# A change to a kernel

A Trainium2 kernel in Tile. Each change is traced through the code before it is run; then its result is given, and at the end why.

## The inputs

From the reference program:

~~~python
D_MODEL = 1024
BATCH = 1
SEQ = 512
DEPTH = 2
GRID_W = 64
CTX_LEN = 256
N_MIXERS = 2
N_HEADS = 8
KV_HEADS = 2
GROUP = N_HEADS // KV_HEADS
HEAD_DIM = D_MODEL // N_HEADS
Q_DIM = N_HEADS * HEAD_DIM
KV_DIM = KV_HEADS * HEAD_DIM
AXIS_DIM = HEAD_DIM // 2
AXIS_PAIRS = AXIS_DIM // 2
ROPE_THETA = 10000.0
Q_BLOCK = 128
ATTN_SCALE = 1.0 / math.sqrt(HEAD_DIM)
POOL_WINDOWS = (2, 4, 8, 16)
POOL_GROUPS = len(POOL_WINDOWS)
POOL_CH = D_MODEL // POOL_GROUPS
D_FF = 2816
CONV_W = 3
N_MOD = 6
EPS = 1e-6
kernel_name = "hybrid_attn_pool_convffn_diffusion_trunk"
_drawn_inputs = setup_inputs
def setup_inputs(seed: int = 0) -> dict:
    key = jax.random.key(seed)
    ks = jax.random.split(key, 32)
    f32 = jnp.float32
    n_attn = (DEPTH + N_MIXERS - 1) // N_MIXERS
    n_pool = DEPTH // N_MIXERS
    nrm = lambda k, shape, s: jax.random.normal(k, shape, f32) * s
    gain = lambda k, shape: 1.0 + 0.05 * jax.random.normal(k, shape, f32)
    return {
        "x": nrm(ks[0], (BATCH, SEQ, D_MODEL), 1.0),
        "c": nrm(ks[1], (BATCH, D_MODEL), 1.0),
        "ctx": nrm(ks[2], (BATCH, CTX_LEN, D_MODEL), 1.0),
        "c_ctx": nrm(ks[3], (D_MODEL,), 1.0),
        "w_mod": nrm(ks[4], (DEPTH, D_MODEL, N_MOD * D_MODEL), 0.5 * D_MODEL ** -0.5),
        "b_mod": nrm(ks[5], (DEPTH, N_MOD * D_MODEL), 0.02),
        "g_pre_mix": gain(ks[6], (DEPTH, D_MODEL)),
        "g_post_mix": gain(ks[7], (DEPTH, D_MODEL)),
        "g_pre_ffn": gain(ks[8], (DEPTH, D_MODEL)),
        "g_post_ffn": gain(ks[9], (DEPTH, D_MODEL)),
        "w_qkv": nrm(ks[10], (n_attn, D_MODEL, Q_DIM + 2 * KV_DIM), D_MODEL ** -0.5),
        "g_q": gain(ks[11], (n_attn, HEAD_DIM)),
        "g_k": gain(ks[12], (n_attn, HEAD_DIM)),
        "w_o": nrm(ks[13], (n_attn, Q_DIM, D_MODEL), Q_DIM ** -0.5),
        "w_pool": nrm(ks[14], (n_pool, POOL_GROUPS, POOL_CH, POOL_CH), POOL_CH ** -0.5),
        "b_pool": nrm(ks[15], (n_pool, POOL_GROUPS, POOL_CH), 0.02),
        "pool_scale": gain(ks[16], (n_pool, D_MODEL)),
        "w_up": nrm(ks[17], (DEPTH, D_MODEL, 2 * D_FF), D_MODEL ** -0.5),
        "conv_w": nrm(ks[18], (DEPTH, CONV_W, D_FF), CONV_W ** -0.5),
        "conv_b": nrm(ks[19], (DEPTH, D_FF), 0.02),
        "w_down": nrm(ks[20], (DEPTH, D_FF, D_MODEL), D_FF ** -0.5),
    }
def setup_inputs(seed=0):
    import zlib
    import numpy as np
    out = dict(_drawn_inputs(seed))
    spreads = {}
    factors = {'g_pre_mix': 3.556,
     'g_post_mix': 2.795,
     'g_post_ffn': 2.804,
     'g_q': 8.0,
     'g_k': 8.0,
     'b_pool': 8.0,
     'pool_scale': 4.211,
     'conv_b': 8.0}
    for name, (base, spread) in spreads.items():
        noise = np.random.default_rng([zlib.crc32(name.encode()), seed]).standard_normal(out[name].shape)
        drawn = base * np.exp(spread * noise) if base else spread * noise
        out[name] = __import__('jax').numpy.asarray(drawn.astype(out[name].dtype))
    for name, factor in factors.items():
        out[name] = (out[name] * factor).astype(out[name].dtype)
    return out
~~~

## The kernel

This version passes the check below.

~~~python
import math
from contextlib import ExitStack
import numpy as np
import concourse.bass as bass
import concourse.tile as tile
from concourse import mybir
from concourse._compat import with_exitstack
from concourse.masks import make_identity
F32 = mybir.dt.float32
F32R = mybir.dt.float32r
AF = mybir.ActivationFunctionType
ALU = mybir.AluOpType
AX = mybir.AxisListType
P = 128
D = 1024
SEQ = 512
CTX = 256
KT = D // P
TT = SEQ // P
CT = CTX // P
H = 8
KV = 2
GRP = H // KV
HD = 128
NK = SEQ + CTX
NKT = NK // P
DFF = 2816
FT = DFF // P
GRID_W = 64
THETA = 10000.0
EPS = 1e-6
SCALE = 1.0 / math.sqrt(HD)
WINDOWS = (2, 4, 8, 16)
HALO = 8
BW = 3 * P + 2 * HALO
NSLOT = 64
@with_exitstack
def trunk(ctx: ExitStack, tc: tile.TileContext, a, out: bass.AP):
    nc = tc.nc
    V, S, G, T = nc.vector, nc.scalar, nc.gpsimd, nc.tensor
    const = ctx.enter_context(tc.tile_pool(name="const", bufs=1))
    wp = ctx.enter_context(tc.tile_pool(name="wp", bufs=5))
    work = ctx.enter_context(tc.tile_pool(name="work", bufs=4))
    small = ctx.enter_context(tc.tile_pool(name="small", bufs=4))
    dram = ctx.enter_context(tc.tile_pool(name="dram", bufs=2, space=bass.MemoryType.DRAM))
    def psum_pool(name):
        return tc.tile_pool(name=name, bufs=1, space=bass.MemoryType.PSUM, reuse_waits="tile")
    banks = ExitStack()
    psum = banks.enter_context(psum_pool("psum0"))
    bank_ = [psum.tile([P, 512], F32, name=f"b{i}") for i in range(8)]
    def bank(i):
        return bank_[i]
    base = nc.bump_sbuf(NSLOT * 2048)[0]
    def place(name, i, shape, dt=F32R):
        return nc.alloc_sbuf_tensor_at(name, [P, *shape], dt, offset=base + int(i * 2048)).ap()
    def slots(name, i, n, dt=F32R):
        return place(name, i, (n, 512), dt)
    def flat(z):
        return z.rearrange("p a b -> p (a b)")
    def rows(name, i, n=2, dt=F32):
        return flat(slots(name, i, n, dt))
    def F(z):
        return z.bitcast(F32)
    ident = const.tile([P, P], F32, name="ident")
    make_identity(nc, ident)
    mhalf = const.tile([P, 8], F32, name="mhalf")
    G.memset(mhalf, -0.5)
    ones = const.tile([33, P], F32R, name="ones")
    one32 = slots("one32", 16, 1, F32)[:33, 0, :P]
    V.memset(one32, 1.0)
    V.tensor_copy(ones, one32)
    gcols = const.tile([P, 4, 2, KT], F32, name="gcols")
    bmod = const.tile([P, 2, 6, KT], F32, name="bmod")
    convc = const.tile([P, 2, FT, 4], F32, name="convc")
    mods = const.tile([P, 2, 6, KT], F32, name="mods")
    cmods = const.tile([P, 2, KT], F32, name="cmods")
    Acol = const.tile([P, 2, 2, KT], F32, name="Acol")
    Acx = const.tile([P, KT], F32, name="Acx")
    Gcol = const.tile([P, 2, 2, KT], F32, name="Gcol")
    scrow = rows("scrow", 60)
    Grow = const.tile([P, D], F32, name="Grow")
    cvt = slots("cvt", 62, 2, F32)
    h32 = const.tile([P, KT, P], F32, name="h32")
    x = [const.tile([P, D], F32, name=f"x{t}") for t in range(TT)]
    def mm3(ps, lhs, rhs, first, last):
        (lh, ll), (rh, rl) = lhs, rhs
        T.matmul(ps, lh, rh, start=first, stop=False)
        T.matmul(ps, lh, rl, start=False, stop=False)
        T.matmul(ps, ll, rh, start=False, stop=last)
    def split(hi, lo, src):
        S.copy(hi, src)
        V.tensor_sub(lo, src, F(hi))
    def load_raw(src):
        raw = wp.tile([P, 1024], F32, tag="raw", name="raw", bufs=2)
        nc.sync.dma_start(out=raw, in_=src)
        return raw
    def load_w(src, n, dst=None):
        raw = load_raw(src)
        if dst is None:
            hi = wp.tile([P, 1024], F32R, tag="whi", name="whi")
            lo = wp.tile([P, 1024], F32R, tag="wlo", name="wlo")
        else:
            hi, lo = dst
        split(hi, lo, raw)
        return tuple(z.rearrange("p (a b) -> p a b", a=n) for z in (hi, lo))
    def row_tile(name):
        return work.tile([P, D], F32, tag="row", name=name)
    def power(v, n):
        r = small.tile([P, 4], F32, tag="rr", name="rr")
        G.tensor_tensor(r[:, :n], v, mhalf[:, :n], op=ALU.pow)
        return r[:, :n]
    def rstd(ss, n, dim):
        v = small.tile([P, 4], F32, tag="rv", name="rv")
        V.tensor_scalar(v[:, :n], ss, 1.0 / dim, EPS, op0=ALU.mult, op1=ALU.add)
        return power(v[:, :n], n)
    HALVES = (slice(0, 512), slice(512, D))
    def rstd_halves(halves, junk):
        ss = small.tile([P, 2], F32, tag="ss2", name="ss2")
        v = small.tile([P, 2], F32, tag="rv2", name="rv2")
        for c in range(2):
            S.activation(junk[:, HALVES[c]], halves[c], AF.Square, accum_out=ss[:, c:c + 1])
        V.tensor_scalar(v[:, 0:1], ss[:, 0:1], 1.0 / D, EPS, op0=ALU.mult, op1=ALU.add)
        V.tensor_scalar(v[:, 1:2], ss[:, 1:2], 1.0 / D, v[:, 0:1], op0=ALU.mult, op1=ALU.add)
        return power(v[:, 1:2], 1)
    def rstd_row(src, junk):
        ss = small.tile([P, 1], F32, tag="ss", name="ss")
        S.activation(junk, src, AF.Square, accum_out=ss)
        return rstd(ss, 1, D)
    mjunk = rows("mjunk", 50)
    mraw = [None]
    def mod_chunk(i, v, j):
        raw = row_tile("mraw") if mraw[0] is None else mraw[0]
        nc.sync.dma_start(out=raw, in_=a["w_mod"][i, v, j])
        bias = bmod[:, i, v, j:j + 1]
        V.tensor_tensor_reduce(raw, raw, scrow, 1.0, bias, ALU.mult, ALU.add, mods[:, i, v, j:j + 1])
    def mod_vector(i, v, then=None):
        def last():
            mod_chunk(i, v, KT - 1)
            if then is not None:
                then()
        return [lambda j=j: mod_chunk(i, v, j) for j in range(KT - 1)] + [last]
    def gain_col(i, n):
        V.scalar_tensor_tensor(Acol[:, i, n, :], mods[:, i, 3 * n + 1, :], 1.0, gcols[:, n, i, :],
                               op0=ALU.add, op1=ALU.mult)
    def gate_col(i, n):
        V.tensor_mul(Gcol[:, i, n, :], mods[:, i, 3 * n + 2, :], gcols[:, 2 + n, i, :])
    def to_row(dst, col):
        d = dram.tile([KT, P], F32, tag="bounce", name="bounce")
        nc.sync.dma_start(out=d.rearrange("j p -> p j"), in_=col)
        nc.sync.dma_start(out=dst, in_=d.rearrange("j p -> (j p)").unsqueeze(0).broadcast_to([P, D]))
    bg = []
    def background(n):
        for _ in range(min(n, len(bg))):
            bg.pop(0)()
    hT = slots("hT", 0, 2 * KT)
    def h_ops(sl):
        return [(hT[:, k, sl], hT[:, KT + k, sl]) for k in range(KT)]
    def halves(z):
        return [z[:, c] for c in HALVES]
    def pre_norm(t, pair, xn, A, Bc):
        r = rstd_halves(halves(x[t]), xn)
        ps = [z.rearrange("p (j s) -> p j s", s=P) for z in pair]
        sl = slice(t * P, (t + 1) * P)
        for c in range(2):
            V.tensor_scalar(xn[:, HALVES[c]], x[t][:, HALVES[c]], r, None, op0=ALU.mult)
            for j in range(4):
                f = 4 * c + j
                T.transpose(ps[c][:, j, :], xn[:, f * P:(f + 1) * P], ident)
        for c in range(2):
            for j in range(4):
                f = 4 * c + j
                if c == 0:
                    V.tensor_scalar(h32[:, f, :], ps[c][:, j, :], A[:, f:f + 1], Bc[:, f:f + 1],
                                    op0=ALU.mult, op1=ALU.add)
                else:
                    S.activation(h32[:, f, :], ps[c][:, j, :], AF.Identity, bias=Bc[:, f:f + 1], scale=A[:, f:f + 1])
        for c in range(2):
            k = slice(4 * c, 4 * c + 4)
            split(hT[:, k, sl], hT[:, KT + 4 * c:KT + 4 * c + 4, sl], h32[:, k, :])
    def post_norm(y, junk, Gt, t):
        r = rstd_halves(y, junk)
        for c in range(2):
            V.scalar_tensor_tensor(y[c], y[c], r, Gt[:, HALVES[c]], op0=ALU.mult, op1=ALU.mult)
            V.tensor_add(x[t][:, HALVES[c]], x[t][:, HALVES[c]], y[c])
    def out_proj(tiles, order, lhs, src, nk, done, each, last=4):
        nb = nk // 2
        def block(t, c, kk, w):
            for k2 in range(2):
                k = 2 * kk + k2
                mm3(B2[t][c], lhs(k, t), (w[0][:, k2, :], w[1][:, k2, :]), k == 0, k == nk - 1)
        tail = []
        for c in range(2):
            for kk in range(nb):
                w = load_w(src(c, kk), 2)
                if c == 1 and kk >= nb - last:
                    tail.append((kk, w))
                else:
                    for t in (order if c == 0 and kk == 0 else tiles):
                        block(t, c, kk, w)
                each(c, kk)
        for t in tiles:
            for kk, w in tail:
                block(t, 1, kk, w)
            done(t)
    crow = row_tile("crow")
    nc.sync.dma_start(out=crow, in_=a["c"][0].broadcast_to([P, D]))
    S.activation(scrow, crow, AF.Silu)
    nc.sync.dma_start(out=bmod, in_=a["b_mod"])
    nc.sync.dma_start(out=gcols, in_=a["gcols"])
    cscrow = rows("cscrow", 48)
    mraws = [rows(f"mraw{n}", 54 + 2 * n) for n in range(3)]
    first = [(v, j) for j in range(KT) for v in range(2)]
    def first_load():
        n = len(KT * [0]) * 2 - len(first)
        v, j = first.pop(0)
        raw = mraws[n % 3]
        nc.sync.dma_start(out=raw, in_=a["w_mod"][0, v, j])
        bias = bmod[:, 0, v, j:j + 1]
        V.tensor_tensor_reduce(mjunk, raw, cscrow, 1.0, bias, ALU.mult, ALU.add, cmods[:, v, j:j + 1])
        V.tensor_tensor_reduce(raw, raw, scrow, 1.0, bias, ALU.mult, ALU.add, mods[:, 0, v, j:j + 1])
    ccrow = row_tile("ccrow")
    nc.sync.dma_start(out=ccrow, in_=a["c"][1].broadcast_to([P, D]))
    S.activation(cscrow, ccrow, AF.Silu)
    first_load()
    xnT = []
    for n in range(CT + TT):
        xn = rows(f"xn{n}", 16 + 2 * n)
        if n < CT:
            src = row_tile("cx")
            nc.sync.dma_start(out=src, in_=a["ctx"][n * P:(n + 1) * P, :])
        else:
            src = x[n - CT]
            nc.sync.dma_start(out=src, in_=a["x"][(n - CT) * P:(n - CT + 1) * P, :])
        r = rstd_row(src, xn)
        S.activation(xn, src, AF.Copy, scale=r)
        xnT.append(xn)
        if n % 2 == 1:
            first_load()
    cTs = [(slots(f"cT{n}", 44 + 2 * n, 2), slots(f"c32{n}", 52 + n, 1, F32)[:, 0, :CTX]) for n in range(2)]
    hh32 = h32.rearrange("p (n a) b -> p n (a b)", n=2)
    wkv = []
    for j in range(KT):
        while first and first[0][1] <= j:
            first_load()
        js = slice(j, j + 1)
        V.scalar_tensor_tensor(Acol[:, 0, 0, js], mods[:, 0, 1, js], 1.0, gcols[:, 0, 0, js], op0=ALU.add, op1=ALU.mult)
        V.scalar_tensor_tensor(Acx[:, js], cmods[:, 1, js], 1.0, gcols[:, 0, 0, js], op0=ALU.add, op1=ALU.mult)
        if j % 2 == 0:
            i = 28 + 2 * j
            wkv.append(load_w(a["w_qkv"][2, j // 2], 2, (rows(f"wkvh{j}", i, dt=F32R), rows(f"wkvl{j}", i + 2, dt=F32R))))
        f = slice(j * P, (j + 1) * P)
        for n in range(CT + TT):
            tp = bank(7)[:, n * P:(n + 1) * P] if n < CT else bank(6)[:, (n - CT) * P:(n - CT + 1) * P]
            T.transpose(tp, xnT[n][:, f], ident)
        cT, c32 = cTs[j % 2]
        h1 = hh32[:, j % 2, :]
        S.activation(h1, bank(6), AF.Identity, bias=mods[:, 0, 0, js], scale=Acol[:, 0, 0, js])
        S.activation(c32, bank(7)[:, :CTX], AF.Identity, bias=cmods[:, 0, js], scale=Acx[:, js])
        split(hT[:, j, :], hT[:, KT + j, :], h1)
        split(cT[:, 0, :CTX], cT[:, 1, :CTX], c32)
        w = (wkv[j // 2][0][:, j % 2, :], wkv[j // 2][1][:, j % 2, :])
        for n in range(CT + TT):
            if n < CT:
                lhs = [cT[:, z, n * P:(n + 1) * P] for z in range(2)]
            else:
                lhs = h_ops(slice((n - CT) * P, (n - CT + 1) * P))[j]
            mm3(bank(n), lhs, w, j == 0, j == KT - 1)
    rope = slots("rope", 44, 2, F32).rearrange("p c (t d) -> p c t d", d=HD)
    gqk = row_tile("gqk")
    ropeg = [slots(f"ropeg{n}", 56 + 2 * n, 2, F32).rearrange("p c (t d) -> p c t d", d=HD) for n in range(2)]
    def fold_rope():
        nc.sync.dma_start(out=rope, in_=a["rope"])
        nc.sync.dma_start(out=gqk[:, :HD], in_=a["g_q"].broadcast_to([P, HD]))
        nc.sync.dma_start(out=gqk[:, HD:2 * HD], in_=a["g_k"].broadcast_to([P, HD]))
        nc.sync.dma_start(out=convc, in_=a["conv"])
        for n in (1, 0):
            gv = gqk[:, n * HD:(n + 1) * HD]
            V.tensor_mul(ropeg[n][:, 0], rope[:, 0], gv.unsqueeze(1).broadcast_to([P, TT, HD]))
            for ax in range(2):
                for hf in range(2):
                    d0, d1 = ax * 64 + hf * 32, ax * 64 + (1 - hf) * 32
                    V.tensor_mul(ropeg[n][:, 1, :, d0:d0 + 32], rope[:, 1, :, d0:d0 + 32],
                                 gv[:, d1:d1 + 32].unsqueeze(1).broadcast_to([P, TT, 32]))
    def rotate(src, n, t, nh, t1, t2):
        cos, sin = ropeg[n][:, 0, t], ropeg[n][:, 1, t]
        V.tensor_mul(t1.rearrange("p (h d) -> p h d", d=HD), src.rearrange("p (h d) -> p h d", d=HD),
                     cos.unsqueeze(1).broadcast_to([P, nh, HD]))
        s4 = src.rearrange("p (y f d) -> p y f d", f=2, d=32)
        o4 = t2.rearrange("p (y f d) -> p y f d", f=2, d=32)
        r4 = sin.rearrange("p (x f d) -> p x f d", f=2, d=32)
        for hf in range(2):
            V.tensor_mul(o4[:, :, hf, :].rearrange("p (h x) d -> p h x d", x=2),
                         s4[:, :, 1 - hf, :].rearrange("p (h x) d -> p h x d", x=2),
                         r4[:, :, hf, :].unsqueeze(1).broadcast_to([P, nh, 2, 32]))
        V.tensor_add(t1, t1, t2)
    kvg = [place(f"kv{g}", 16 + 6 * g, (4, NK)) for g in range(KV)]
    kT = [[kvg[g][:, z, :] for z in range(2)] for g in range(KV)]
    vT = [[kvg[g][:, 2 + z, :].rearrange("p (n d) -> p n d", d=HD) for z in range(2)] for g in range(KV)]
    def do_kv(n):
        ps = bank(n)
        k = ps[:, :KV * HD]
        ssk = small.tile([P, 4], F32, tag="ssk", name="ssk")
        row = row_tile("kn")
        t1, t2, kn = (row[:, i * 256:(i + 1) * 256] for i in range(3))
        for h in range(KV):
            S.activation(kn[:, h * HD:(h + 1) * HD], k[:, h * HD:(h + 1) * HD], AF.Square, accum_out=ssk[:, h:h + 1])
        r = rstd(ssk[:, :KV], KV, HD)
        vi = TT + n if n < CT else n - CT
        for g in range(KV):
            split(vT[g][0][:, vi, :], vT[g][1][:, vi, :], ps[:, (KV + g) * HD:(KV + g + 1) * HD])
        if n < CT:
            for h in range(KV):
                V.scalar_tensor_tensor(kn[:, h * HD:(h + 1) * HD], k[:, h * HD:(h + 1) * HD], r[:, h:h + 1],
                                       gqk[:, HD:2 * HD], op0=ALU.mult, op1=ALU.mult)
        else:
            rotate(k, 1, n - CT, KV, t1, t2)
            for h in range(KV):
                S.activation(kn[:, h * HD:(h + 1) * HD], t1[:, h * HD:(h + 1) * HD], AF.Copy, scale=r[:, h:h + 1])
        for g in range(KV):
            T.transpose(ps[:, g * P:(g + 1) * P], kn[:, g * HD:(g + 1) * HD], ident)
        for g in range(KV):
            split(kT[g][0][:, vi * P:(vi + 1) * P], kT[g][1][:, vi * P:(vi + 1) * P], ps[:, g * P:(g + 1) * P])
    qT = [[slots(f"qT{c}{z}", 28 + 8 * c + 4 * z, 4) for z in range(2)] for c in range(KV)]
    pT = [[place(f"pT{n}{z}", 44 + 6 * n + 3 * z, (NKT, 256)) for z in range(2)] for n in range(2)]
    def q_mm(c, t, ps, ws, ks):
        for k in ks:
            hi, lo = ws[k // 2]
            mm3(ps, h_ops(slice(t * P, (t + 1) * P))[k], (hi[:, k % 2, :], lo[:, k % 2, :]), k == 0, k == KT - 1)
    def q_done(c, t, ps):
        ssq = small.tile([P, 4], F32, tag="ssq", name="ssq")
        row = row_tile("qr")
        t1, t2 = row[:, :512], row[:, 512:]
        for h in range(4):
            S.activation(t2[:, h * HD:(h + 1) * HD], ps[:, h * HD:(h + 1) * HD], AF.Square, accum_out=ssq[:, h:h + 1])
        r = rstd(ssq, 4, HD)
        rs = small.tile([P, 4], F32, tag="rs", name="rs")
        V.tensor_scalar(rs, r, SCALE, None, op0=ALU.mult)
        rotate(ps, 0, t, 4, t1, t2)
        for h in range(4):
            S.activation(t1[:, h * HD:(h + 1) * HD], t1[:, h * HD:(h + 1) * HD], AF.Copy, scale=rs[:, h:h + 1])
        for h in range(4):
            T.transpose(ps[:, h * P:(h + 1) * P], t1[:, h * HD:(h + 1) * HD], ident)
        hi, lo = (z[:, :, t * P:(t + 1) * P] for z in qT[c])
        split(hi, lo, ps.rearrange("p (h s) -> p h s", h=4))
    fold_rope()
    wq = [load_w(a["w_qkv"][0, kk], 2) for kk in range(4)]
    qbank = [6, 7, 6, 7]
    for t in range(TT):
        q_mm(0, t, bank(qbank[t]), wq, range(KT))
        if t == 0:
            for n in range(CT + TT):
                do_kv(n)
        q_done(0, t, bank(qbank[t]))
    mraw[0] = rows("mraw", 62)
    bg += mod_vector(0, 2, lambda: (gate_col(0, 0), to_row(Grow, Gcol[:, 0, 0, :])))
    bg += mod_vector(0, 3) + mod_vector(0, 4, lambda: gain_col(0, 1))
    banks.close()
    psum = banks.enter_context(psum_pool("psum1"))
    sc_ps = [psum.tile([P, 1024], F32, name=f"sc{i}") for i in range(2)]
    tp_ps = [psum.tile([P, 512], F32, name=f"tp{i}") for i in range(2)]
    inner = ExitStack()
    psum = inner.enter_context(psum_pool("psum1q"))
    q1_ps = [psum.tile([P, 512], F32, name=f"q1{i}") for i in range(2)]
    heads = [(g, t, hh) for g in range(KV) for t in range(TT) for hh in range(GRP)]
    p_of = {}
    tp_n = [0]
    def tp_next():
        tp_n[0] += 1
        return tp_ps[tp_n[0] % 2]
    def scores(i):
        g, t, hh = heads[i]
        ps = sc_ps[i % 2]
        ql = tuple(z[:, hh, t * P:(t + 1) * P] for z in qT[g])
        for sl in (slice(0, SEQ), slice(SEQ, NK)):
            mm3(ps[:, sl], ql, [z[:, sl] for z in kT[g]], True, True)
        nm = small.tile([P, 1], F32, tag="nm", name="nm")
        V.tensor_reduce(nm, ps[:, :NK], axis=AX.X, op=ALU.max, negate=True)
        p = row_tile("p")[:, :NK]
        sm = small.tile([P, 1], F32, tag="sm", name="sm")
        S.activation(p, ps[:, :NK], AF.Exp, bias=nm, accum_out=sm)
        ri = small.tile([P, 1], F32, tag="ri", name="ri")
        V.reciprocal(ri, sm)
        S.activation(p, p, AF.Copy, scale=ri)
        p_of[i] = p
    def values(i):
        g, t, hh = heads[i]
        p = p_of.pop(i)
        pt = pT[hh // 2]
        for n in range(2):
            tp = tp_next()[:, :3 * P]
            for kt in range(3):
                T.transpose(tp[:, kt * P:(kt + 1) * P], p[:, (3 * n + kt) * P:(3 * n + kt + 1) * P], ident)
            hi, lo = (z[:, 3 * n:3 * n + 3, (hh % 2) * P:(hh % 2 + 1) * P] for z in pt)
            split(hi, lo, tp.rearrange("p (k s) -> p k s", k=3))
        if hh % 2 == 0:
            return
        po = tp_next()[:, :256]
        for kt in range(NKT):
            mm3(po, [z[:, kt, :] for z in vT[g]], [z[:, kt, :] for z in pt], kt == 0, kt == NKT - 1)
        hi, lo = (z[:, hh - 1:hh + 1, t * P:(t + 1) * P] for z in qT[g])
        split(hi, lo, po.rearrange("p (h s) -> p h s", h=2))
    wo_dst = [None] * 5 + [(rows("wo5h", 56, dt=F32R), rows("wo5l", 58, dt=F32R)),
                           (rows("wo6h", 16, dt=F32R), rows("wo6l", 18, dt=F32R)),
                           (rows("wo7h", 20, dt=F32R), rows("wo7l", 62, dt=F32R))]
    wo, fill = [], []
    def wo_block(t, n, y_ps):
        c, kk = n // 4, n % 4
        hi, lo = wo[n]
        for k2 in range(2):
            k = 2 * kk + k2
            lhs = [z[:, k % 4, t * P:(t + 1) * P] for z in qT[k // 4]]
            mm3(y_ps[c], lhs, (hi[:, k2, :], lo[:, k2, :]), k == 0, k == KT - 1)
        if n == 7:
            row = row_tile("mixrow")
            post_norm(y_ps, row, Grow, t)
            pre_norm(t, y_ps, row, Acol[:, 0, 1], mods[:, 0, 3])
    DEPTH = 2
    for i in range(len(heads) + DEPTH):
        if i == len(heads) // 2 + DEPTH:
            inner.close()
            psum = inner.enter_context(psum_pool("psum1y"))
            y_ps = [psum.tile([P, 512], F32, name=f"y{c}") for c in range(2)]
        if i < len(heads):
            scores(i)
            g, t, hh = heads[i]
            if g == 0:
                if i == 0:
                    wq = [load_w(a["w_qkv"][1, kk], 2) for kk in range(4)]
                q_mm(1, t, q1_ps[t % 2], wq, range(2 * hh, 2 * hh + 2))
                if hh == GRP - 1:
                    q_done(1, t, q1_ps[t % 2])
                background(1 + i % 2)
            elif len(wo) < 8:
                for _ in range(2):
                    n = len(wo)
                    wo.append(load_w(a["w_o"][n // 4, n % 4], 2, wo_dst[n]))
        for _ in range(min(2, len(fill))):
            fill.pop(0)(y_ps)
        if i >= DEPTH:
            values(i - DEPTH)
            g, t, hh = heads[i - DEPTH]
            if g == 1 and hh == GRP - 1:
                fill += [lambda y, t=t, n=n: wo_block(t, n, y) for n in range(8)]
    inner.close()
    banks.close()
    psum = banks.enter_context(psum_pool("psum2"))
    B2 = [[psum.tile([P, 512], F32, name=f"b{i}{c}") for c in range(2)] for i in range(4)]
    for f in fill:
        f(B2[2])
    def up(i, aT, per_pair, early=2):
        def mm(ps, w, sl):
            hs = h_ops(sl)
            for n in range(2):
                for k in range(KT):
                    mm3(ps[n][:, sl], (w[n][0][:, k, :], w[n][1][:, k, :]), hs[k], k == 0, k == KT - 1)
        def act(f):
            ps = B2[f % 4]
            gate, val = ps
            cc = convc[:, i, f, :]
            cv = cvt[:, f % 2, :]
            S.activation(cv, gate, AF.Identity, bias=cc[:, 3:4], scale=cc[:, 1:2])
            V.scalar_tensor_tensor(cv[:, 1:], gate[:, :SEQ - 1], cc[:, 0:1], cv[:, 1:], op0=ALU.mult, op1=ALU.add)
            V.scalar_tensor_tensor(cv[:, :SEQ - 1], gate[:, 1:], cc[:, 2:3], cv[:, :SEQ - 1],
                                   op0=ALU.mult, op1=ALU.add)
            S.activation(cv, cv, AF.Silu)
            V.tensor_mul(cv, val, cv)
            split(aT[f][:, 0, :], aT[f][:, 1, :], cv)
        load = lambda f: [load_w(a["w_up"][i, f, n], KT) for n in range(2)]
        ws = [load(f) for f in range(early)]
        for half in range(2):
            for f in range(early):
                mm(B2[f], ws[f], slice(half * 256, (half + 1) * 256))
                if half:
                    act(f)
        for f in range(early, FT):
            mm(B2[f % 4], load(f), slice(0, SEQ))
            act(f)
            per_pair(f)
    a0 = [slots(f"a0_{f}", 16 + 2 * f, 2) for f in range(FT)]
    mraw[0] = None
    bg += mod_vector(0, 5, lambda: (gate_col(0, 1), to_row(Grow, Gcol[:, 0, 1, :])))
    bg += mod_vector(1, 0) + mod_vector(1, 1, lambda: gain_col(1, 0))
    bg += mod_vector(1, 2, lambda: gate_col(1, 0))
    bg += mod_vector(1, 3) + mod_vector(1, 4, lambda: gain_col(1, 1))
    bg += mod_vector(1, 5, lambda: gate_col(1, 1))
    up(0, a0, lambda f: background(3))
    Gm1 = flat(cvt)
    hTp = [[slots(f"hTp{n}{z}", 32 + 4 * n + 2 * z, 2) for z in range(2)] for n in range(2)]
    wpl_dst = [[rows(f"wpl{n}{z}", i + 2 * z, dt=F32R) for z in range(2)] for n, i in enumerate((16, 20))]
    Arow, Brow = rows("Arow", 24), rows("Brow", 26)
    bandt = rows("band", 28, 4)[:, :4 * BW].rearrange("p (g b) -> p g b", g=4)
    bp = rows("bp", 60, dt=F32R)
    wpl, hx = [], []
    def pool_bias():
        ps, b = row_tile("psr"), row_tile("bpr")
        nc.sync.dma_start(out=ps, in_=a["pool_scale"].broadcast_to([P, D]))
        V.memset(b[0:33, :], 0.0)
        nc.sync.dma_start(out=b[0:1, :], in_=a["b_pool"])
        nc.sync.dma_start(out=b[32:33, :], in_=a["b_pool"])
        V.tensor_mul(b[0:33, :], b[0:33, :], ps[0:33, :])
        S.copy(bp[0:33, :], b[0:33, :])
        V.tensor_sub(bp[32:33, :], b[32:33, :], F(bp[32:33, :]))
        return ps
    def pool_weights(ps):
        for kk in range(2):
            raw = load_raw(a["w_pool"][kk])
            V.tensor_mul(raw, raw, ps)
            hi, lo = wpl_dst[kk]
            split(hi, lo, raw)
            wpl.append(tuple(z.rearrange("p (g e) -> p g e", g=4) for z in (hi, lo)))
    def mix(t):
        ps = [z.rearrange("p (j s) -> p j s", s=P) for z in B2[t]]
        var = 0 if t == 0 else 2 if t == TT - 1 else 1
        hi, lo = (z.rearrange("p a (j s) -> p (a j) s", s=P) for z in hTp[t % 2])
        for c in range(2):
            for i in range(4):
                j = 4 * c + i
                g = j // 2
                f = slice(j * P, (j + 1) * P)
                parts = [(hx[t], slice(var * P, (var + 1) * P), slice(0, P))]
                if t > 0:
                    parts.append((hx[t - 1], slice(3 * P, 3 * P + HALO), slice(0, HALO)))
                if t < TT - 1 and g > 0:
                    parts.append((hx[t + 1], slice(3 * P + HALO, BW), slice(P - HALO, P)))
                for n, (h, bs, os) in enumerate(parts):
                    T.matmul(ps[c][:, i, os], h[:, f], bandt[:, g, bs], start=n == 0, stop=n == len(parts) - 1)
            k = slice(4 * c, 4 * c + 4)
            split(hi[:, k, :], lo[:, k, :], ps[c])
        for g in range(4):
            y = B2[t][g // 2][:, (g % 2) * 256:(g % 2 + 1) * 256]
            for k in range(2):
                j = 2 * g + k
                mm3(y, (hi[:, j, :], lo[:, j, :]), (wpl[k][0][:, g, :], wpl[k][1][:, g, :]), k == 0, False)
            T.matmul(y, ones, bp[0:33, g * 256:(g + 1) * 256], start=False, stop=True)
        row = row_tile("mixrow")
        post_norm(B2[t], row, Gm1, t)
        pre_norm(t, B2[t], row, Acol[:, 1, 1], mods[:, 1, 3])
    hx_at = (40, 42)
    def after_ffn0(t):
        h = rows(f"hx{t}", hx_at[t]) if t < 2 else row_tile("hx")
        post_norm(B2[t], h, Grow, t)
        r = rstd_halves(halves(x[t]), h)
        for c in HALVES:
            V.scalar_tensor_tensor(h[:, c], x[t][:, c], r, Arow[:, c], op0=ALU.mult, op1=ALU.mult)
            V.tensor_add(h[:, c], h[:, c], Brow[:, c])
        hx.append(h)
        if t > 0:
            mix(t - 1)
        if t == TT - 1:
            mix(t)
    ps_row = []
    def each0(c, kk):
        background(1)
        if c == 0 and kk == 8:
            background(100)
        if c == 0 and kk == 10:
            to_row(Gm1, Gcol[:, 1, 0, :])
            ps_row.append(pool_bias())
        if c == 1 and kk == 4:
            pool_weights(ps_row[0])
            to_row(Arow, Acol[:, 1, 0, :])
            to_row(Brow, mods[:, 1, 0, :])
            nc.sync.dma_start(out=bandt, in_=a["band"])
    def down(i, aT, done, each):
        out_proj(range(TT), (2, 3, 0, 1), lambda k, t: [aT[k][:, z, t * P:(t + 1) * P] for z in range(2)],
                 lambda c, kk: a["w_down"][i, c, kk], FT, done, each)
    down(0, a0, after_ffn0, each0)
    a1 = [slots(f"a1_{f}", 16 + 2 * f, 2) for f in range(FT)]
    up(1, a1, lambda f: None)
    to_row(Grow, Gcol[:, 1, 1, :])
    def finish(t):
        row = row_tile("outrow")
        post_norm(B2[t], row, Grow, t)
        nc.sync.dma_start(out=out[t * P:(t + 1) * P, :], in_=x[t])
    down(1, a1, finish, lambda c, kk: None)
    banks.close()
def _constants():
    f = np.float32
    rows = SEQ // GRID_W
    pairs = HD // 4
    r = np.repeat(np.arange(rows, dtype=f), GRID_W)
    c = np.tile(np.arange(GRID_W, dtype=f), rows)
    iv = (f(THETA) ** (-np.arange(pairs, dtype=f) / f(pairs))).astype(f)
    ang = np.stack([r[:, None] * iv, c[:, None] * iv], axis=1).astype(f)
    cos, sin = np.cos(ang), np.sin(ang)
    C = np.stack([cos, cos], axis=2).reshape(TT, P, HD)
    Sn = np.stack([-sin, sin], axis=2).reshape(TT, P, HD)
    rope = np.ascontiguousarray(np.stack([C, Sn]).transpose(2, 0, 1, 3)).astype(f)
    t = np.arange(SEQ)
    band = np.zeros((P, 4, BW), f)
    for g, w in enumerate(WINDOWS):
        lo, hi = np.clip(t - w // 2, 0, SEQ), np.clip(t + (w - w // 2), 0, SEQ)
        m = ((t[:, None] >= lo) & (t[:, None] < hi)).astype(f) * (f(1.0) / (hi - lo).astype(f))
        e = m - np.eye(SEQ, dtype=f)
        for v, k in enumerate((0, 1, TT - 1)):
            band[:, g, v * P:(v + 1) * P] = e[k * P:(k + 1) * P, k * P:(k + 1) * P]
        band[:, g, 3 * P:3 * P + HALO] = e[0:P, P:P + HALO]
        band[:, g, 3 * P + HALO:] = e[2 * P:3 * P, 2 * P - HALO:2 * P]
    return rope, band
def _layout(x, c, ctx, c_ctx, w_mod, b_mod, g_pre_mix, g_post_mix, g_pre_ffn, g_post_ffn,
            w_qkv, g_q, g_k, w_o, w_pool, b_pool, pool_scale, w_up, conv_w, conv_b, w_down):
    n = np.ascontiguousarray
    col = lambda v: v.reshape(*v.shape[:-1], KT, P)
    rope, band = _constants()
    m = {
        "x": x.reshape(SEQ, D),
        "ctx": ctx.reshape(CTX, D),
        "c": np.stack([c.reshape(1, D), c_ctx.reshape(1, D)]),
        "gcols": col(np.stack([g_pre_mix, g_pre_ffn, g_post_mix, g_post_ffn])).transpose(3, 0, 1, 2),
        "w_mod": w_mod.reshape(2, D, 6, KT, P).transpose(0, 2, 3, 4, 1),
        "b_mod": b_mod.reshape(2, 6, KT, P).transpose(3, 0, 1, 2),
        "g_q": g_q.reshape(1, HD),
        "g_k": g_k.reshape(1, HD),
        "w_qkv": w_qkv.reshape(4, 2, P, 3, 512).transpose(3, 0, 2, 1, 4).reshape(3, 4, P, 1024),
        "w_o": w_o.reshape(4, 2, P, 2, 512).transpose(3, 0, 2, 1, 4).reshape(2, 4, P, 1024),
        "w_pool": w_pool.reshape(4, 2, P, 256).transpose(1, 2, 0, 3).reshape(2, P, 1024),
        "b_pool": b_pool.reshape(1, D),
        "pool_scale": pool_scale.reshape(1, D),
        "w_up": w_up.reshape(2, KT, P, 2, FT, P).transpose(0, 4, 3, 2, 1, 5).reshape(2, FT, 2, P, KT * P),
        "conv": np.concatenate([conv_w, conv_b[:, None, :]], axis=1).reshape(2, 4, FT, P).transpose(3, 0, 2, 1),
        "w_down": w_down.reshape(2, FT // 2, 2, P, 2, 512).transpose(0, 4, 1, 3, 2, 5).reshape(2, 2, FT // 2, P, 1024),
        "rope": rope,
        "band": band,
    }
    return {k: n(v) for k, v in m.items()}
def kernel(**inputs):
    import concourse.bacc as bacc
    from concourse.bass_utils import run_bass_kernel_spmd
    nc = bacc.Bacc("TRN2", target_bir_lowering=False, num_devices=1, dynamic_dma_scratch_size=1024)
    arrays, aps = {}, {}
    for name, v in _layout(**{k: np.asarray(v) for k, v in inputs.items()}).items():
        arrays[f"in_{name}"] = v
        aps[name] = nc.dram_tensor(f"in_{name}", v.shape, mybir.dt.from_np(v.dtype), kind="ExternalInput").ap()
    out = nc.dram_tensor("out_x", (SEQ, D), F32, kind="ExternalOutput").ap()
    with tile.TileContext(nc) as tc:
        trunk(tc, aps, out)
    r = run_bass_kernel_spmd(nc, [arrays], core_ids=[0])
    return r.results[0]["out_x"].reshape(1, SEQ, D)
~~~

## The check

Each version is built for the chip and then run in the instruction-level simulator with its race detector on. The run must end, and the outputs must be finite and agree with the reference within bounds. A version can fail by a data race, a semaphore race, a deadlock, NaN or inf, wrong values, a read of memory that it has not written, or a refusal by the build. The simulator fills memory that was never written with NaN and refuses most reads of bytes that still belong to an earlier tile. Tile gives a tile its slot at its first write; tiles of one tag take their slots in the order in which the code first writes them, while other ready work may be reordered; a deadlock over slots is found when the kernel is built.

## Change 1, to the kernel above

~~~diff
--- before.py
+++ after.py
@@ -177,12 +177,14 @@
         for c in range(2):
             k = slice(4 * c, 4 * c + 4)
             split(hT[:, k, sl], hT[:, KT + 4 * c:KT + 4 * c + 4, sl], h32[:, k, :])
-    def post_norm(y, junk, Gt, t):
-        r = rstd_halves(y, junk)
-        for c in range(2):
-            V.scalar_tensor_tensor(y[c], y[c], r, Gt[:, HALVES[c]], op0=ALU.mult, op1=ALU.mult)
-            V.tensor_add(x[t][:, HALVES[c]], x[t][:, HALVES[c]], y[c])
-    def out_proj(tiles, order, lhs, src, nk, done, each, last=4):
+    def post_norm(y, row, Gt, t):
+        r = rstd_halves(y, row)
+        for c in range(2):
+            V.tensor_mul(row[:, HALVES[c]], y[c], Gt[:, HALVES[c]])
+        for c in range(2):
+            xc = x[t][:, HALVES[c]]
+            V.scalar_tensor_tensor(xc, row[:, HALVES[c]], r, xc, op0=ALU.mult, op1=ALU.add)
+    def out_proj(tiles, order, lhs, src, nk, done, each, last=4, dst=()):
         nb = nk // 2
         def block(t, c, kk, w):
             for k2 in range(2):
@@ -191,8 +193,9 @@
         tail = []
         for c in range(2):
             for kk in range(nb):
-                w = load_w(src(c, kk), 2)
-                if c == 1 and kk >= nb - last:
+                n = kk - (nb - last) if c else -1
+                w = load_w(src(c, kk), 2, dst[n] if 0 <= n < len(dst) else None)
+                if n >= 0:
                     tail.append((kk, w))
                 else:
                     for t in (order if c == 0 and kk == 0 else tiles):
@@ -464,7 +467,8 @@
                                    op0=ALU.mult, op1=ALU.add)
             S.activation(cv, cv, AF.Silu)
             V.tensor_mul(cv, val, cv)
-            split(aT[f][:, 0, :], aT[f][:, 1, :], cv)
+            for half in range(2):
+                split(aT[half][f][:, 0, :], aT[half][f][:, 1, :], cv[:, half * 256:(half + 1) * 256])
         load = lambda f: [load_w(a["w_up"][i, f, n], KT) for n in range(2)]
         ws = [load(f) for f in range(early)]
         for half in range(2):
@@ -476,7 +480,12 @@
             mm(B2[f % 4], load(f), slice(0, SEQ))
             act(f)
             per_pair(f)
-    a0 = [slots(f"a0_{f}", 16 + 2 * f, 2) for f in range(FT)]
+    LAST = 8
+    EARLY = FT - 2 * LAST
+    def gated(name):
+        at = lambda h, f: 16 + (2 * f + h if f < EARLY else 2 * EARLY + 2 * LAST * h + f - EARLY)
+        return [[place(f"{name}_{h}_{f}", at(h, f), (2, 256)) for f in range(FT)] for h in range(2)]
+    a0 = gated("a0")
     mraw[0] = None
     bg += mod_vector(0, 5, lambda: (gate_col(0, 1), to_row(Grow, Gcol[:, 0, 1, :])))
     bg += mod_vector(1, 0) + mod_vector(1, 1, lambda: gain_col(1, 0))
@@ -485,12 +494,13 @@
     bg += mod_vector(1, 5, lambda: gate_col(1, 1))
     up(0, a0, lambda f: background(3))
     Gm1 = flat(cvt)
-    hTp = [[slots(f"hTp{n}{z}", 32 + 4 * n + 2 * z, 2) for z in range(2)] for n in range(2)]
     wpl_dst = [[rows(f"wpl{n}{z}", i + 2 * z, dt=F32R) for z in range(2)] for n, i in enumerate((16, 20))]
     Arow, Brow = rows("Arow", 24), rows("Brow", 26)
     bandt = rows("band", 28, 4)[:, :4 * BW].rearrange("p (g b) -> p g b", g=4)
+    hTp = [[slots(f"hTp{n}{z}", 32 + 4 * n + 2 * z, 2) for z in range(2)] for n in range(2)]
+    wtail = [tuple(rows(f"wtail{n}{z}", 4 * n + 2 * z, dt=F32R) for z in range(2)) for n in range(4)]
     bp = rows("bp", 60, dt=F32R)
-    wpl, hx = [], []
+    wpl, hx, mixrow = [], [], []
     def pool_bias():
         ps, b = row_tile("psr"), row_tile("bpr")
         nc.sync.dma_start(out=ps, in_=a["pool_scale"].broadcast_to([P, D]))
@@ -534,20 +544,27 @@
             T.matmul(y, ones, bp[0:33, g * 256:(g + 1) * 256], start=False, stop=True)
         row = row_tile("mixrow")
         post_norm(B2[t], row, Gm1, t)
-        pre_norm(t, B2[t], row, Acol[:, 1, 1], mods[:, 1, 3])
-    hx_at = (40, 42)
+        mixrow.append(row)
+    def mixed(t):
+        pre_norm(t, B2[t], mixrow[t], Acol[:, 1, 1], mods[:, 1, 3])
     def after_ffn0(t):
-        h = rows(f"hx{t}", hx_at[t]) if t < 2 else row_tile("hx")
+        if t == 1:
+            nc.sync.dma_start(out=bandt, in_=a["band"])
+        h = row_tile("hx") if t < 2 else rows(f"hx{t}", 36 + 2 * t)
         post_norm(B2[t], h, Grow, t)
         r = rstd_halves(halves(x[t]), h)
         for c in HALVES:
-            V.scalar_tensor_tensor(h[:, c], x[t][:, c], r, Arow[:, c], op0=ALU.mult, op1=ALU.mult)
-            V.tensor_add(h[:, c], h[:, c], Brow[:, c])
+            V.tensor_mul(h[:, c], x[t][:, c], Arow[:, c])
+        for c in HALVES:
+            V.scalar_tensor_tensor(h[:, c], h[:, c], r, Brow[:, c], op0=ALU.mult, op1=ALU.add)
         hx.append(h)
         if t > 0:
             mix(t - 1)
         if t == TT - 1:
-            mix(t)
+            for n in range(TT):
+                if n == 2:
+                    mix(t)
+                mixed(n)
     ps_row = []
     def each0(c, kk):
         background(1)
@@ -556,23 +573,23 @@
         if c == 0 and kk == 10:
             to_row(Gm1, Gcol[:, 1, 0, :])
             ps_row.append(pool_bias())
-        if c == 1 and kk == 4:
-            pool_weights(ps_row[0])
+        if c == 1 and kk == FT // 2 - LAST:
             to_row(Arow, Acol[:, 1, 0, :])
             to_row(Brow, mods[:, 1, 0, :])
-            nc.sync.dma_start(out=bandt, in_=a["band"])
-    def down(i, aT, done, each):
-        out_proj(range(TT), (2, 3, 0, 1), lambda k, t: [aT[k][:, z, t * P:(t + 1) * P] for z in range(2)],
-                 lambda c, kk: a["w_down"][i, c, kk], FT, done, each)
-    down(0, a0, after_ffn0, each0)
-    a1 = [slots(f"a1_{f}", 16 + 2 * f, 2) for f in range(FT)]
+            pool_weights(ps_row[0])
+    def down(i, aT, done, each, last, dst=()):
+        def lhs(k, t):
+            return [aT[t // 2][k][:, z, t % 2 * P:(t % 2 + 1) * P] for z in range(2)]
+        out_proj(range(TT), (2, 3, 0, 1), lhs, lambda c, kk: a["w_down"][i, c, kk], FT, done, each, last, dst)
+    down(0, a0, after_ffn0, each0, LAST, wtail)
+    a1 = gated("a1")
     up(1, a1, lambda f: None)
     to_row(Grow, Gcol[:, 1, 1, :])
     def finish(t):
         row = row_tile("outrow")
         post_norm(B2[t], row, Grow, t)
         nc.sync.dma_start(out=out[t * P:(t + 1) * P, :], in_=x[t])
-    down(1, a1, finish, lambda c, kk: None)
+    down(1, a1, finish, lambda c, kk: None, 4)
     banks.close()
 def _constants():
     f = np.float32
~~~

### Trace

1. Hunks in order.
- `post_norm`: the scaled product goes to `row` instead of back into PSUM `y`; x is updated by one fused op.
- `out_proj`: adds `dst`; tail index `n = kk - (nb - last)`.
- `act`: two 256-column splits into `aT[half][f]`.
- `gated`: a0/a1 placement, one slot (2 × 256 × 4 = 2048 B) per half and f.
- New `wtail` in slots 0–15; `hTp` only moves textually; new list `mixrow`.
- `mix`/`mixed`: `pre_norm` is split off and deferred.
- `after_ffn0`: band load at t == 1; hx0/hx1 become "row" tiles, hx2/hx3 go to slots 40 and 42; affine reordered.
- `each0`: Arow, Brow and `pool_weights` move to c == 1, kk == 3.
- `down`: half-indexed lhs and tail length; down(1) has `last` 4 and no dst.

2. `post_norm`. `V.tensor_mul(row, y[c], Gt)` has one PSUM input (y) and one SBUF input (Gt). The Trainium skill's limit of one PSUM tensor input per VectorE instruction is kept. The fused op reads `row` and `xc` from SBUF, both at partition 0, so the quadrants match. `xc` is output and in1 with the identical pattern. Algebra: (y·G)·r + x equals the old (y·r·G) + x. `row` first takes the Square junk from ScalarE, then is wholly rewritten; Tile orders those accesses to one tile. In `wo_block`, `pre_norm` then reuses the row as its junk and `xn`, after the fused read. Sound.

3. `gated` addresses. LAST 8, EARLY 22 − 16 = 6. For f < 6, slot 16 + 2f + h: 16..27. For f ≥ 6, h = 0: 28 + (f − 6) = 28..43; h = 1: 44..59. No two coincide and the top is 59, below scrow/bp at 60 and cvt at 62. Old a0 covered the same 16..59. Up(0) is emitted after the `fill` blocks that read qT (28..43) and the wo weights, so overwriting them follows those reads.

4. Shapes. `cv[:, half*256:(half+1)*256]` is [P,256], matching `aT[half][f][:, 0, :]`. `lhs`: `t % 2 * P` parses as (t%2)·P; t = 0 takes half 0 columns 0–127, t = 3 takes half 1 columns 128–255. Every token block is the one formerly read. `half` is local to `act`, so up's own loop variable is untouched.

5. `out_proj` indices, down(0): nb = 11. c = 0 gives n = −1, dst None, blocks run. c = 1: kk 0,1,2 give −3..−1 and run at once; kk 3..6 give n 0..3 into wtail; kk 7..10 give 4..7 and use the pool. Tail weights held: four in wtail, four in whi/wlo with 5 bufs. Could the pool starve? The previous five are released by the c = 0 and c = 1, kk ≤ 2 matmuls, none of which need tail tiles. Down(1): n ≥ 0 from kk 7, four pool tiles, dst empty. No cycle.

6. wtail over hT: `rows` at 4n + 2z, two slots each, exactly 0..15. hT's previous readers are up(0)'s matmuls, all emitted earlier. Next writer is `pre_norm`. Was it left inside `mix`, it would overwrite wtail during the tail; here `mixed(n)` is reached only in `if t == TT - 1`, after t = 3's tail blocks. So all four sets of reads precede it, and Tile's access tracking orders them.

7. wpl 16..23, Arow 24–25, Brow 26–27 cover a0 f 0..5, both halves. They are written in `each0(1, 3)`. Blocks kk 0,1,2 read k 0..5 for all four t before that call; kk = 3 is queued in the tail and begins at k = 6. The gains come from layer-1 modulation, drained by `background(100)` at c == 0, kk == 8. `ps_row[0]` exists since kk == 10. Each buffer's old contents are finished with.

8. Half-0 slots 28..43 are read in the tail by t = 0 and 1. `done(1)` follows block(1). Then: band (6400 B of 8192) 28..31; hTp 32..39, first written in mix(0) inside `done(1)`; hx2 at 40–41, hx3 at 42–43. t = 2 and 3 read only 44..59. At t = 0, could anything touch half 0? hx0 is a row tile and mix is skipped. Does mix(0) find band written? The t == 1 DMA precedes it.

9. "row" tag, 4 bufs. psr and bpr finish by `pool_weights`. Then hx0, hx1, mixrow0 (at t = 1) and mixrow1 (t = 2): four live. mixrow2 at t = 3 needs one: hx0's last read is mix(1)'s `hx[t - 1]`, which depends on no later row. Live then: hx1, mixrow0, 1, 2. mixrow3 comes after mix(2)'s last read of hx1 and after mixed(0), mixed(1). All waits point backwards, so no deadlock appears.

10. Last call: mix(2), mixed(0), mixed(1), mix(3), mixed(2), mixed(3). Each `mixrow` index exists when it is read. mix(3) reads hx2, hx3 and wpl, none overwritten by pre_norm, which writes the row, h32, hT, B2[n] and its small tiles. B2[n] is finished by its own post_norm. `hTp[t % 2]` reuse, mix(2) over mix(0), follows mix(0)'s matmuls.

11. Affine: x·A, then h·r + B, same value as before. r is consumed before another four small tiles are needed. Junk Square in h precedes its overwrite.

12. a1 overwrites band, wpl, hx and hTp in up(1), emitted after mix(3) and all mixed calls. Up(1)'s pool weights need the four tail tiles released, already read. PSUM groups in the longer tail sit in separate banks B2[t][1].

13. Weighing: no fault remains. The riskiest access is wtail in hT's bytes, closed by deferring `mixed` under `if t == TT - 1`; next is the row count, closed by hx0's last read in mix(1). The forecast is a pass.

Verdict before the run: it passes the check (chance of passing: 90 in 100).

### Result

The version passed the check.

## Why change 1 passed

A near version read memory that it had not written, or went out of bounds:

~~~text
RuntimeError: Attempt to read data for sbuf tensor a0_0_6_2713 (id: 365) accessed memory that's potentially conflicting with
  - band_4547 (line 55, id: 597)
~~~

From that version to this one:

~~~diff
--- before.py
+++ after.py
@@ -501,5 +501,5 @@
     wtail = [tuple(rows(f"wtail{n}{z}", 4 * n + 2 * z, dt=F32R) for z in range(2)) for n in range(4)]
     bp = rows("bp", 60, dt=F32R)
-    wpl, hx = [], []
+    wpl, hx, mixrow = [], [], []
     def pool_bias():
         ps, b = row_tile("psr"), row_tile("bpr")
@@ -545,6 +545,10 @@
         row = row_tile("mixrow")
         post_norm(B2[t], row, Gm1, t)
-        pre_norm(t, B2[t], row, Acol[:, 1, 1], mods[:, 1, 3])
+        mixrow.append(row)
+    def mixed(t):
+        pre_norm(t, B2[t], mixrow[t], Acol[:, 1, 1], mods[:, 1, 3])
     def after_ffn0(t):
+        if t == 1:
+            nc.sync.dma_start(out=bandt, in_=a["band"])
         h = row_tile("hx") if t < 2 else rows(f"hx{t}", 36 + 2 * t)
         post_norm(B2[t], h, Grow, t)
@@ -558,5 +562,8 @@
             mix(t - 1)
         if t == TT - 1:
-            mix(t)
+            for n in range(TT):
+                if n == 2:
+                    mix(t)
+                mixed(n)
     ps_row = []
     def each0(c, kk):
@@ -571,5 +578,4 @@
             to_row(Brow, mods[:, 1, 0, :])
             pool_weights(ps_row[0])
-            nc.sync.dma_start(out=bandt, in_=a["band"])
     def down(i, aT, done, each, last, dst=()):
         def lhs(k, t):
~~~

The riskiest reuse is `bandt` on slots 28 to 31. `gated` puts half 0 of f at slot 28 + (f − 6) for f ≥ 6, so `a0_0_6` through `a0_0_9` lie in those slots, and the 6400 bytes of `band` start on `a0_0_6`. With `LAST` 8, kk = 3 (k = 6 and 7) is the first tail block, and the tail's matmuls are written only after all loads. Token tiles 0 and 1 read half 0; 2 and 3 read half 1, at 44 to 59.

The passing version issues the DMA under `if t == 1:` in `after_ffn0`, which `done(t)` calls after tile 1's tail blocks. Every read of `a0_0_6` thus precedes the write in the code, and Tile orders them.

The near version issued it in `each0` at `c == 1 and kk == FT // 2 - LAST`, kk = 3, before any tail matmul. Its message names exactly that pair: a read of `a0_0_6` meeting `band`. The deciding rule, from the checker and this message, is that an old tile must not be read after a later tile takes its bytes, unless the old tile is written again first.

The near version also kept `pre_norm` inside `mix`, so tile 0's write to `hT` would fall on `wtail` before tiles 2 and 3 read it. The message does not report this; not run. `mixed` moves that call out.

On a chip. No chip run of this version is shown, and a pass in the simulator leaves that open.

The trace in hindsight. The forecast was right. Step 8 decided it: half 0 at 28 to 43 is finished once `block(1)` has run, and the band DMA follows; the near version's message confirms this hazard. Step 6 found the `wtail` risk as well; the passing version does not have it, and the near run stopped without reporting on it. Step 9's recount holds: four "row" buffers, with mixrow2 taking the place of hx0 after mix(1). The pass settles its doubt about a deadlock over slots. Step 7 credits `background(100)` with draining the layer-1 modulation, but the 20 calls of `background(3)` in `up(0, ...)` already cover all 56 chunks; its conclusion stands.

To carry over. When a deferred tail still reads old buffers that new fixed-address tensors overlay, list which slots each tail iteration reads and check that each overlay's first write is issued after the last of those reads.
